# A change to a kernel

A Trainium2 kernel in Tile. Each change is traced through the code before it is run; then its result is given, and at the end why.

## The inputs

From the reference program:

~~~python
D_MODEL = 1024
BATCH = 1
SEQ = 512
DEPTH = 2
CHUNK = 64
N_META = 16
Q_BLOCK = 128
HEAD_DIM = 64
DIFF_WIDTH = D_MODEL // 2
FOX_WIDTH = D_MODEL - DIFF_WIDTH
DIFF_HEADS = DIFF_WIDTH // (2 * HEAD_DIM)
FOX_HEADS = FOX_WIDTH // HEAD_DIM
ROT_DIM = HEAD_DIM // 4
ROPE_THETA = 500000.0
RMS_EPS = 1e-6
SUBLN_EPS = 1e-5
COL_SIZES = (DIFF_WIDTH, DIFF_WIDTH, DIFF_WIDTH, DIFF_WIDTH,
             FOX_WIDTH, FOX_WIDTH, FOX_WIDTH, FOX_HEADS, FOX_WIDTH)
D_IN = 4 * DIFF_WIDTH + 4 * FOX_WIDTH + FOX_HEADS
DEPTH_2 = 1
MEM_LEN = 256
NSA_HEADS = 8
NSA_KV_HEADS = 2
NSA_GROUP = NSA_HEADS // NSA_KV_HEADS
SB_HEADS = 8
MIX_WIDTH = (NSA_HEADS + SB_HEADS) * HEAD_DIM
CMP_LEN = 32
CMP_STRIDE = 16
CMP_HIDDEN = 256
SEL_BLOCK = 64
SEL_TOPK = 16
WINDOW = 512
ROT_DIM_2 = HEAD_DIM // 4
MEM_HEADS = 4
D_FF = 2816
NORM_EPS = 1e-6
NEG = -1e30
FORCE_SCORE = 1e4
KV_W = NSA_KV_HEADS * HEAD_DIM
IN_COLS = sum(IN_SPLITS)
_drawn_inputs = setup_inputs
def setup_inputs(seed=0):
    out = dict(first_inputs(seed))
    for name, value in second_inputs(seed + 1).items():
        if name != "x":
            out[name + "_2"] = value
    return out
def setup_inputs(seed=0):
    import zlib
    import numpy as np
    out = dict(_drawn_inputs(seed))
    spreads = {}
    factors = {'forget_bias': 3.593,
     'subln_gain': 5.716,
     'nsa_q_norm_2': 8.0,
     'nsa_kc_norm_2': 8.0,
     'nsa_ks_norm_2': 8.0,
     'nsa_kw_norm_2': 8.0,
     'cmp_pos_k_2': 8.0,
     'cmp_pos_v_2': 3.254,
     'mem_x_norm_2': 8.0,
     'mem_kv_norm_2': 8.0,
     'mem_q_norm_2': 8.0,
     'mem_k_norm_2': 8.0,
     'ffn2_norm_2': 3.24}
    for name, (base, spread) in spreads.items():
        noise = np.random.default_rng([zlib.crc32(name.encode()), seed]).standard_normal(out[name].shape)
        drawn = base * np.exp(spread * noise) if base else spread * noise
        out[name] = __import__('jax').numpy.asarray(drawn.astype(out[name].dtype))
    for name, factor in factors.items():
        out[name] = (out[name] * factor).astype(out[name].dtype)
    return out
~~~

## The kernel

This version passes the check below. Parts that the changes do not touch are left out, as marked.

~~~python
import heapq
import math
from contextlib import ExitStack
import numpy as np
import concourse.bass as bass
import concourse.tile as tile
from concourse import mybir
from concourse.masks import make_identity
F32 = mybir.dt.float32
F32R = mybir.dt.float32r
BF16 = mybir.dt.bfloat16
I32 = mybir.dt.int32
AF = mybir.ActivationFunctionType
ALU = mybir.AluOpType
AX = mybir.AxisListType
PSUM = bass.MemoryType.PSUM
NEG = -1.0e30
AHEAD = 2
MEM_AB, MEM_STEP, MEM_PRI = 3000.0, 1289.1, 300
SB_FIRST = 1
PT_ACT = (0, 2)
RATIO1 = 2.6
LEFT0 = (9, 9, 9, 0, 0)
LEFT1 = (9, 4, 9, 9, 9)
RL0, RL1, ML0, ML1 = 1.5, 1.5, 2253.99, 2253.99
OPENS = (3, 2)
OPEN_B = 3
CMP_PRI = 300
ATT_PRI = 300
WIDE = (False, True)
EVP = 400
CMP_LAT, MIN_STEP, MIN_STEP2 = 1210.79, 2253.99, 642.83
RAW, W32 = 2, 2
PS_MM, PS_S, PS_T = 3, 2, 2
LAT_EV, LAT_AB, LAT_BC, LAT_RS, LAT_SQ, LAT_HN = 1198.41, 4638.24, 1494.88, 2534.34, 1669.91, 4000.0
RATIO, RATIO_NSA, RATIO_SB = 2.6, 1.3, 1.63
T = 512
NM = 16
TT = T + NM
KD = 8
SEG1 = [(0, 264), (264, 528)]
SEG2 = [(0, 512)]
SEGX = [(16, 528)]
XT = [(NM + 128 * t, 128) for t in range(4)]
FREQS = [1.0, 0.1939227432012558, 0.03760603070259094, 0.007292664609849453,
         0.0014142135623842478, 0.00027424818836152554, 5.3182957344688475e-05,
         1.0313385246263351e-05]
UNITS = [("d", i) for i in range(4)] + [("f", i) for i in range(4)]
COLS = {"dq": 0, "dk": 512, "dv": 1024, "dg": 1536, "fq": 2048, "fk": 2560, "fv": 3072, "fg": 3592}
GA0 = (0, 2, 2, 1, 1, 0, 0, 2)
GA1 = (0, 2, 2, 1, 1, 0, 0, 2)
MEM_AT = (3, 5)
ROUNDS = ((0, 8), (8, 8), (16, 6))
# ... lines 54 to 59 stand in the diff
def shape_constants():
    half = 8
    inv = (1.0 / (np.float32(500000.0) ** (np.arange(0, 16, 2, dtype=np.float32) / np.float32(16)))).astype(np.float32)
    ang = np.arange(TT, dtype=np.float32)[:, None] * inv[None, :]
    rope = np.zeros((128, 2, TT), np.float32)
    rope[:, 0] = 1.0
    for b in (0, 64):
        rope[b:b + half, 0] = np.cos(ang).T
        rope[b + half:b + 2 * half, 0] = np.cos(ang).T
        rope[b:b + half, 1] = -np.sin(ang).T
        rope[b + half:b + 2 * half, 1] = np.sin(ang).T
    i = np.arange(128)[:, None]
    j = np.arange(128)[None, :]
    mask = np.zeros((128, 3, 128), np.float32)
    mask[:, 0][(j // 64) > (i // 64)] = NEG
    mask[:, 1][j > i] = NEG
    mask[:, 2][j >= i] = NEG
    tq = np.arange(T).reshape(4, 128).T
    n = np.arange(32)
    ok = (16 * n + 31)[None, None, :] <= tq[:, :, None]
    ok[:, :, 31] = False
    cmpm = np.zeros((128, 2, 4, 32), np.float32)
    cmpm[:, 0] = ok
    cmpm[:, 1] = np.where(ok, 0.0, NEG)
    sel = np.zeros((128, 8, 128), np.float32)
    for g in range(3):
        for h in range(8):
            sel[32 * g + h, h] = 1.0
    freq = np.broadcast_to(np.asarray(FREQS, np.float32), (128, 8))
    parts = {"rope": rope, "mask": mask, "cmp": cmpm, "sel": sel, "freq": freq}
    return np.ascontiguousarray(np.concatenate([parts[n].reshape(128, -1) for n, _ in CONSTS], axis=1))
def layer_order(l):
    o = []
    gates = [(u + "g", i) for u, i in UNITS]
    for n, (u, i) in enumerate(UNITS):
        o += [(u + x, i) for x in "vkq"]
        for _ in range((GA0, GA1)[l][n]):
            o.append(gates.pop(0))
    return o + [("o", d) for d in range(KD)]
class Stream:
    def __init__(self, net, pool, plan, ahead):
        self.net, self.pool, self.plan, self.ahead = net, pool, plan, ahead
        self.at = 0
        self.ready = {}
        self.used = 0
    def fill(self, n):
        nc = self.net.nc
# ... lines 107 to 118 left out
    def get(self, key, ahead=None):
        self.fill(self.used + 1 + (self.ahead if ahead is None else ahead))
        k, hi, lo = self.ready.pop(self.used)
        assert k == key, (k, key)
        self.used += 1
        return hi, lo
def weight_plan(A):
    plan = []
    def cut(key, src, cols, rows=None):
        r0, r1 = rows or (0, src.shape[0])
        plan.append((key, [src[r0:r1, cols[0]:cols[1]]], (r1 - r0) // 128, cols[1] - cols[0]))
# ... lines 130 to 166 left out
    for half in range(2):
        for c in range(2):
            rows, cols = 128 * half, slice(512 * c, 512 * c + 512)
            plan.append((("mix", "oa", half, c), [wo[r + rows:r + rows + 128, cols] for r in (0, 256)], 2, 512))
# ... lines 171 to 176 left out
class Prep:
    def __init__(self, net, gain, a, b):
        self.net, self.gain, self.a, self.b = net, gain, a, b
        self.X = [None] * KD
        self.ready = False
        self.R = None
    def split(self, d, a=None, b=None):
        net, n = self.net, self.b - self.a
        a, b = a or 0, b or n
        if a == 0:
            self.X[d] = net.parts_of(net.xp, f"x{d}", n)
        net.split(tuple(x[:, a:b] for x in self.X[d]), net.h[d][:, self.a + a:self.a + b], self.gain[:, d:d + 1])
class Net:
    def __init__(self, ctx, tc, A, out):
        self.ctx, self.tc, self.nc, self.A, self.out = ctx, tc, tc.nc, A, out
        self.cp = ctx.enter_context(tc.tile_pool(name="const", bufs=1))
        self.hp = ctx.enter_context(tc.tile_pool(name="resid", bufs=1))
        self.xp = ctx.enter_context(tc.tile_pool(name="xparts", bufs=1))
        self.small = ctx.enter_context(tc.tile_pool(name="small", bufs=6))
# ... lines 196 to 202 left out
    def ps_mm(self):
        return self.psum.tile([128, 512], F32, tag="mm", name="mm", bufs=PS_MM)
    def ps_s(self):
# ... lines 206 to 210 left out
    def at(self, delay, fn):
        self.seq += 1
        heapq.heappush(self.events, (self.clock + delay, self.seq, fn))
# ... lines 214 to 256 left out
    def dense(self, ps, m, W, c0, X, seg, ks=None):
# ... lines 258 to 261 left out
        for k in range(*(ks or (0, nk))):
            xh, xl = X(k)
# ... lines 264 to 268 left out
    def dense_tok(self, ps, Ws, c0, n, X, t0):
        k, nk = 0, sum(W[0].shape[1] for W in Ws)
        for hi, lo in Ws:
            for kk in range(hi.shape[1]):
                xh, xl = (x[:, t0:t0 + 128] for x in X(k))
# ... lines 274 to 279 left out
    def parts(self, key, n=2):
        return [self.ws.get(key + (k,)) for k in range(n)]
    def parts_of(self, pool, tag, n, bufs=1):
        return tuple(pool.tile([128, n], F32R, tag=tag + x, name=tag + x, bufs=bufs) for x in "hl")
    def split(self, dst, src, gain=None):
# ... lines 285 to 289 left out
        else:
            nc.scalar.activation(out=hi, in_=src, func=AF.Copy, scale=gain)
            self.ins.append(nc.vector.scalar_tensor_tensor(out=lo, in0=src, scalar=gain, in1=hi.bitcast(F32),
                                           op0=ALU.mult, op1=ALU.subtract).ins)
        return dst
    def stacks(self, pool, tag, shape, keys, bufs=2):
        S = [pool.tile([128, *shape], F32R, tag=f"{tag}{h}", name=f"{tag}{h}", bufs=bufs) for h in range(2)]
        return S, pool.tile([128, *shape], F32R, tag=tag + "l", name=tag + "l", bufs=bufs) if keys else None
    def stack(self, dst, src, cut):
        nc, v = self.nc, self.nc.vector
        S, L = dst
        for h in range(2):
            own, other = slice(64 * h, 64 * h + 64), slice(64 - 64 * h, 128 - 64 * h)
            hi = cut(S[h])[own]
            nc.scalar.activation(out=hi, in_=src[own], func=AF.Copy)
            if L is not None:
                v.tensor_copy(cut(S[h])[other], src[own])
            v.tensor_tensor(out=cut(S[h])[other] if L is None else cut(L)[own], in0=src[own], in1=hi.bitcast(F32),
                            op=ALU.subtract)
    def qk(self, out, Q, K, h, qc, kc, stop):
        own = slice(64 * h, 64 * h + 64)
        q = Q[0][h]
        self.mm(out, q[(slice(None), *qc)], K[0][h][(slice(None), *kc)], True, False)
        self.mm(out, q[(own, *qc)], K[1][(own, *kc)], False, stop)
    def rsqrt(self, dst, ms, n, p=128):
        v = self.nc.vector
        i = self.small.tile([128, n], I32, tag="rs_i", name="rs_i")
# ... lines 317 to 319 left out
        t, u, z = (self.small.tile([128, n], F32, tag=x, name=x)[:p] for x in ("rs_t", "rs_u", "rs_y"))
# ... lines 321 to 349 left out
    def setup(self):
# ... lines 351 to 371 left out
        with self.tc.tile_pool(name="setup", bufs=1) as sp:
# ... lines 373 to 375 left out
            xs.append(sp.tile([16, 1024], F32, name="xs4"))
# ... lines 377 to 395 left out
            pool = [self.ps_mm, self.ps_s]
            jk = sp.tile([128, 1024], F32, name="jk")
            def square(t):
                n = 128 if t < 4 else 16
                nc.scalar.activation(out=jk[:n], in_=xs[t][:n], func=AF.Square, accum_out=ms[:n, t:t + 1])
# ... lines 401 to 415 left out
            for nm, rows in (("final_gain", 8), ("ffn1_norm_2", 8), ("mix_norm_2", 8),
                             ("mem_x_norm_2", 8), ("mem_kv_norm_2", 8), ("ffn2_norm_2", 8), ("subln_gain", 2)):
                a = A[nm]
# ... lines 419 to 429 left out
            for i, nm in enumerate(("lambda_q1", "lambda_k1", "lambda_q2", "lambda_k2")):
                nc.sync.dma_start(lv[:, i, :], A[nm].rearrange("l d -> (l d)").partition_broadcast(128))
# ... lines 432 to 440 left out
            for nm, s in CONSTS[1:]:
                n = int(np.prod(s))
                cut[nm] = cst[:, o:o + n]
                o += n
            with self.tc.issue_after(self.ins[S_LATE]):
# ... lines 446 to 456 left out
                v.tensor_reduce(out=dots, in_=pr.rearrange("p a (l d) -> p a l d", l=2), axis=AX.X, op=ALU.add)
                nc.scalar.activation(out=dots, in_=dots, func=AF.Exp)
# ... lines 459 to 473 left out
    def norm_feed(self, P, d, a=0, b=None):
# ... lines 475 to 479 left out
        for i in range(1 if P.second is None else 2):
            kw = {} if i == 0 else {"scale": P.second[:, d:d + 1]}
# ... lines 482 to 494 left out
    def norm_end(self, P, token_r=None):
# ... lines 496 to 501 left out
        def sums():
            r = self.small.tile([128, 5], F32, tag="nr", name="nr", bufs=2)
            ms = self.small.tile([128, 5], F32, tag="nm_", name="nm_", bufs=2)
# ... lines 505 to 521 left out
            m2 = self.small.tile([128, 4], F32, tag="nm2_", name="nm2_", bufs=1)
            r2 = self.small.tile([128, 4], F32, tag="nr2", name="nr2", bufs=1)
# ... lines 524 to 539 left out
    def layer(self, l, P, nxt):
# ... lines 541 to 543 left out
        X, R = (lambda k: P.X[k]), P.R
        ws = self.ws
        with ExitStack() as st:
# ... lines 547 to 556 left out
            def evac(t, ps, kind, u, a, b):
# ... lines 558 to 565 left out
                nc.scalar.activation(out=t[:, a:b], in_=ps[:, :n], func=AF.Copy, scale=0.125 if kind == "q" else 1.0)
# ... lines 567 to 571 left out
            def proj(kind, u, i):
                W = ws.get((l, u + kind, i))
# ... lines 574 to 576 left out
                for seg in segs:
                    ps = (self.ps_s if first and kind in PK[l] else self.ps_mm)()
                    self.dense(ps, 128, W, 0, X, seg)
                    pend.append((ps, seg))
# ... lines 581 to 611 left out
            def scores(qT, kT, hh, t, mask, bias, tag, wide=False):
                q0, nq, n = geom(t)
                cuts = [(0, n)] if n <= 512 else [(0, n // 2), (n // 2, n)]
                P_ = ap.tile([128, TT], F32, tag=tag, name=tag, bufs=2)
                nm = self.small.tile([128, 2], F32, tag="nm", name="nm")
                ls = self.small.tile([128, 2], F32, tag="ls", name="ls")
                S = []
                for c, (a, b) in enumerate(cuts):
                    s = (self.ps_mm if wide and (c if len(cuts) == 2 else hh) else self.ps_s)()
                    S.append(s)
                    mms = []
                    w = b - a if nq < 128 else max(b - a, 256)
                    more = bias is not None or (b == n and mask is not None)
                    self.qk(s[:nq, :w], qT, kT, hh, [slice(q0, q0 + nq)], [slice(a, a + w)], not more)
                    if bias is not None:
                        mms.append((bias[:, :nq], self.ck[:, a:b], 0, b - a))
                    if b == n and mask is not None:
                        w = min(128, nq)
                        mms.append((self.identb[:nq, :nq], mask[:nq, :w], b - a - w, w))
                    for x, (lt, rh, o, w) in enumerate(mms):
                        self.mm(s[:nq, o:o + w], lt, rh, False, x == len(mms) - 1)
                    v.tensor_reduce(out=nm[:nq, c:c + 1], in_=s[:nq, :b - a], axis=AX.X, op=ALU.max, negate=True)
                if len(cuts) == 2:
                    v.tensor_tensor(out=nm[:nq, 0:1], in0=nm[:nq, 0:1], in1=nm[:nq, 1:2], op=ALU.min)
                for c, (a, b) in enumerate(cuts):
                    nc.scalar.activation(out=P_[:nq, a:b], in_=S[c][:nq, :b - a], func=AF.Exp, bias=nm[:nq, 0:1],
                                         accum_out=ls[:nq, c:c + 1])
                if len(cuts) == 2:
                    v.tensor_tensor(out=ls[:nq, 0:1], in0=ls[:nq, 0:1], in1=ls[:nq, 1:2], op=ALU.add)
                return P_, ls
# ... lines 642 to 645 left out
            def flip(P_, nq, t, dst):
# ... lines 647 to 650 left out
                for j in range(nb):
                    self.tr(ps[:, 128 * j:128 * j + nq], P_[:nq, NM + 128 * j:NM + 128 * j + 128])
                if nb == 4:
                    psm, o = self.ps_t(), 0
                self.tr(psm[:16, o:o + nq], P_[:nq, 0:NM])
# ... lines 656 to 662 left out
            def diff_unit(i, qT, kT, V, Vm):
                st = {"n": 0}
                On = ap.tile([128, 5, 128], F32, tag="On", name="On", bufs=1)
                ss = self.small.tile([128, 5], F32, tag="ss", name="ss")
                ri = self.small.tile([128, 5], F32, tag="ri", name="ri")
# ... lines 668 to 674 left out
                def a1(t):
# ... lines 676 to 679 left out
                    r1 = self.small.tile([128, 1], F32, tag="r1", name="r1")
                    v.reciprocal(out=r1[:nq], in_=l1[:nq, 0:1])
                    cc = self.small.tile([128, 1], F32, tag="cc", name="cc")
                    v.scalar_tensor_tensor(out=cc[:nq], in0=l0[:nq, 0:1], scalar=r1[:nq],
                                           in1=self.neglam[:nq, l:l + 1], op0=ALU.mult, op1=ALU.mult)
                    v.reciprocal(out=ri[:nq, c:c + 1], in_=l0[:nq, 0:1])
# ... lines 686 to 688 left out
                def b(t, P0):
                    _, nq, n = geom(t)
                    dst = flip_tiles(t)[0]
                    flip(P0, nq, t, dst)
                    self.at(LAT_BC, lambda: pv(t, *dst))
                def pv(t, PT, PTm):
# ... lines 695 to 703 left out
                    nc.scalar.activation(out=On[:nq, c, :], in_=o, func=AF.Copy, scale=ri[:nq, c:c + 1])
                    nc.scalar.activation(out=jk[:nq], in_=On[:nq, c, :], func=AF.Square, accum_out=ss[:nq, c:c + 1])
                    if t < 0:
                        del st["po"]
                    if t == 3:
                        rs = self.small.tile([128, 5], F32, tag="rss", name="rss")
                        v.tensor_scalar(out=ss, in0=ss, scalar1=1.0 / 128, scalar2=1e-5, op0=ALU.mult, op1=ALU.add)
                        self.rsqrt(rs, ss, 5)
                        for c in range(4):
                            nc.scalar.activation(out=On[:, c, :], in_=On[:, c, :], func=AF.Copy, scale=rs[:, c:c + 1])
# ... lines 714 to 717 left out
                def end():
# ... lines 719 to 722 left out
                    nc.scalar.activation(out=Or[:, NM:], in_=ps, func=AF.Copy, scale=self.subln[:, l:l + 1])
                    if not last:
                        ps = self.ps_t()
                        self.tr(ps[:, :16], On[:16, 4, :])
                        nc.scalar.activation(out=Or[:, :NM], in_=ps[:, :16], func=AF.Copy, scale=self.subln[:, l:l + 1])
# ... lines 728 to 731 left out
                for t in tiles:
                    out.append((cost("d", t), lambda t=t: a0(t)))
                    out.append((cost("d", t), lambda t=t: a1(t)))
                return out
            def fox_unit(i, qT, kT, V, Vm):
                st = {}
                Or = ap.tile([128, TT], F32, tag="O", name="Or", bufs=4)
                def a(t, hh):
                    _, nq, n = geom(t)
                    P_, ls = scores(qT, kT, hh, t, self.masks[:, 1], self.sel[:72, 2 * i + hh, :], f"P{hh}",
                                    i == 3 and WIDE[l])
                    rl = self.small.tile([128, 1], F32, tag="rl", name="rl")
                    v.reciprocal(out=rl[:nq], in_=ls[:nq, 0:1])
                    nc.scalar.activation(out=P_[:nq, :n], in_=P_[:nq, :n], func=AF.Copy, scale=rl[:nq])
                    self.at(LAT_AB, lambda: b(t, hh, P_))
                def b(t, hh, P_):
                    _, nq, n = geom(t)
                    if hh == 0:
                        st[t] = flip_tiles(t)
                    flip(P_, nq, t, st[t][hh])
                    if hh == 1:
                        self.at(LAT_BC, lambda: pv(t))
# ... lines 754 to 784 left out
            def gate(u, i):
                W = ws.get((l, u + "g", i))
                d = i + (4 if u == "f" else 0)
                sg = ap.tile([128, TT], F32, tag="G", name="G", bufs=3)
                for a, b in segs_q:
                    n = b - a
                    ps = self.ps_mm()
                    self.dense(ps, 128, W, 0, X, (a, b))
# ... lines 793 to 796 left out
                    nc.scalar.activation(out=th[:, :n], in_=g, func=AF.Tanh, scale=0.5)
# ... lines 798 to 824 left out
            def pump():
                if not state["q"]:
                    if state["next"] < len(UNITS) and UNITS[state["next"]] in units and \
                            (*UNITS[state["next"]], "v") in done and \
                            (UNITS[state["next"]][0] == "d" or done.get("ck")):
# ... lines 830 to 840 left out
            first = True
            gates = [(u, i) for u, i in UNITS]
            for n, (u, i) in enumerate(UNITS):
# ... lines 844 to 846 left out
                if first:
# ... lines 848 to 852 left out
                if first:
                    self.at(0.0, pump)
                    self.forget(l, ap, X, R)
                    done["ck"] = True
                    first = False
# ... lines 858 to 861 left out
            for group in [parts[:n0]] + [[x] for x in parts[n0:]]:
                open_ = []
                for d, s in group:
                    if s is segs_q[0]:
                        W = ws.get((l, "o", d), AHEAD if len(group) == 1 else group[-1][0] - d)
# ... lines 867 to 869 left out
                    open_.append((d, s, (self.ps_mm if len(open_) < 3 else self.ps_s)(), W))
# ... lines 871 to 878 left out
    def forget(self, l, pool, X, R):
# ... lines 880 to 883 left out
        for a, b in SEG1:
            ps = self.ps_mm()
            self.dense(ps, 8, self.ffw[l], 0, X, (a, b))
# ... lines 887 to 889 left out
        nc.scalar.activation(out=e, in_=e, func=AF.Exp, scale=-1.0)
        v.tensor_scalar(out=e, in0=e, scalar1=1.0, scalar2=None, op0=ALU.add)
        nc.scalar.activation(out=y, in_=e, func=AF.Ln)
        nc.scalar.activation(out=z, in_=y, func=AF.Exp, scale=-1.0)
# ... lines 894 to 906 left out
    def ffn(self, f, P, nxt, memory=None):
        nc, v = self.nc, self.nc.vector
        H = [h[:, NM:] for h in self.h]
        with ExitStack() as st:
            ap = st.enter_context(self.tc.tile_pool(name=f + "a", bufs=1))
            mem = self.memory_kv(st) if memory else None
            for r, (m0, n) in enumerate(ROUNDS):
                act = {}
                def up(m):
                    Wg, Wu = self.ws.get((f, "g", m)), self.ws.get((f, "u", m))
                    first = r == 0 and m in FS
                    pg = (self.ps_s if first else self.ps_mm)()
                    self.dense(pg, 128, Wg, 0, lambda k: P.X[k], (0, T))
                    self.wait(lambda: P.ready)
                    R = P.R[:, :T]
# ... lines 922 to 924 left out
                    nc.scalar.activation(out=th, in_=g, func=AF.Tanh, scale=0.5)
                    v.scalar_tensor_tensor(out=g, in0=th, scalar=1.0, in1=g, op0=ALU.add, op1=ALU.mult)
                    pu = (self.ps_s if first else self.ps_mm)()
                    self.dense(pu, 128, Wu, 0, lambda k: P.X[k], (0, T))
# ... lines 929 to 936 left out
                for d in range(KD):
                    W = self.ws.get((f, "d", r, d))
                    ps = self.ps_mm()
# ... lines 940 to 950 left out
    def head_norm(self, pool, x, p, nh, gain, rot):
        v = self.nc.vector
        sq = pool.tile([128, 8, 64], F32, tag="hn_sq", name="hn_sq", bufs=1)
        ss = self.small.tile([128, 8], F32, tag="hn_ss", name="hn_ss")
        rs = self.small.tile([128, 8], F32, tag="hn_rs", name="hn_rs")
        v.tensor_tensor(out=sq[:p, :nh], in0=x, in1=x, op=ALU.mult)
        v.tensor_reduce(out=ss[:p, :nh], in_=sq[:p, :nh], axis=AX.X, op=ALU.add)
# ... lines 958 to 997 left out
    def gain_row(self, pool, names, name, scale=None):
        g = pool.tile([128, len(names), 64], F32, name=name)
        for i, nm in enumerate(names):
            self.nc.sync.dma_start(g[:, i], self.A[nm].rearrange("l d -> (l d)").partition_broadcast(128))
        if scale is not None:
            self.nc.vector.tensor_scalar(out=g, in0=g, scalar1=scale, scalar2=None, op0=ALU.mult)
        return g
    def tables(self):
# ... lines 1006 to 1011 left out
        with self.tc.tile_pool(name="angles", bufs=1) as p:
# ... lines 1013 to 1021 left out
    def memory_kv(self, st):
# ... lines 1023 to 1030 left out
        X = [None] * KD
# ... lines 1032 to 1034 left out
        K = [p.tile([128, 4, 64], F32, name=f"K{t}") for t in range(2)]
        def load(d):
            if d < 2:
                nc.scalar.activation(out=jk, in_=ms[d], func=AF.Square, accum_out=sq[:, d:d + 1])
# ... lines 1039 to 1046 left out
            X[d] = self.split(self.parts_of(p, f"x{d}", 256), mT, self.g_memkv[:, d:d + 1])
# ... lines 1048 to 1050 left out
        def products(x):
            self.wait(lambda: X[KD - 1] is not None)
            Ws = self.parts(("mem", x))
            for t in range(2):
                ps = self.ps_mm()
                self.dense_tok(ps, Ws, 0, 256, lambda k: X[k], 128 * t)
                if x == "v":
                    nc.scalar.activation(out=self.mv[:, t, :], in_=ps[:, :256], func=AF.Copy, scale=r[:, t:t + 1])
                    continue
                nc.scalar.activation(out=K[t].rearrange("p a b -> p (a b)"), in_=ps[:, :256], func=AF.Copy,
                                     scale=r[:, t:t + 1])
                self.head_norm(p, K[t], 128, 4, gk[:, 0:1].to_broadcast([128, 4, 64]), None)
                def flip(t=t):
                    ps = self.ps_t()
                    for i in range(2):
                        self.tr(ps[:, 128 * i:128 * i + 128], K[t][:, 2 * i:2 * i + 2, :].rearrange("p a b -> p (a b)"))
# ... lines 1067 to 1070 left out
    def mixer(self, P, nxt):
# ... lines 1072 to 1074 left out
        X = lambda k: P.X[k]
        with ExitStack() as st:
# ... lines 1077 to 1090 left out
            qp = qst.enter_context(self.tc.tile_pool(name="mq", bufs=1, side="right"))
            cp = cst.enter_context(self.tc.tile_pool(name="cmp", bufs=1, side="right"))
# ... lines 1093 to 1097 left out
            for x in ("kc", "vc"):
                W = self.ws.get(("mix", x))
                ps = self.ps_mm()
                self.dense(ps, 128, W, 0, X, (0, T))
                pend.append((ps, cp.tile([128, T], F32, name=x)))
                if P.ready or x == "vc":
                    self.wait(lambda: P.ready)
                    for ps, c in pend:
                        v.tensor_tensor(out=c, in0=ps, in1=P.R[:, :T], op=ALU.mult)
                        cc.append(c)
# ... lines 1108 to 1123 left out
            for x, n, V in (("sel", 256, vS), ("win", 280, vW)):
                Ws = self.parts(("mix", x), 2 if x == "sel" else 3)
                o = 0 if x == "sel" else 2
                for t in range(4):
                    ps = self.ps_mm()
                    self.dense_tok(ps, Ws, 0, n, X, 128 * t)
                    nc.scalar.activation(out=kk[t][:, o:o + 2].rearrange("p a b -> p (a b)"), in_=ps[:, :128],
                                         func=AF.Copy, scale=rt[:, t:t + 1])
                    nc.scalar.activation(out=V[:, t, :], in_=ps[:, 128:256], func=AF.Copy, scale=rt[:, t:t + 1])
                    if x == "win":
                        nc.scalar.activation(out=gates[:, t, :], in_=ps[:, 256:280], func=AF.Copy,
                                             scale=rt[:, t:t + 1])
# ... lines 1136 to 1139 left out
            nc.scalar.activation(out=gates, in_=gates, func=AF.Exp, scale=-1.0)
            v.tensor_scalar(out=gates, in0=gates, scalar1=1.0, scalar2=None, op0=ALU.add)
            v.reciprocal(out=gates, in_=gates)
            for c in range(2):
                Ws = self.parts(("mix", "q", c))
                for t in range(4):
                    ps = self.ps_mm()
                    self.dense_tok(ps, Ws, 0, 256, X, 128 * t)
                    nc.scalar.activation(out=qs[t].rearrange("p (i a) d -> p i a d", a=2)[:, :, c, :],
                                         in_=ps[:, :256].rearrange("p (i d) -> p i d", i=4), func=AF.Copy,
                                         scale=rt[:, t:t + 1])
# ... lines 1151 to 1155 left out
            rh = self.small.tile([128, 4], F32, tag="rh", name="rh", bufs=1)
            v.tensor_scalar(out=rh, in0=rt, scalar1=0.5, scalar2=None, op0=ALU.mult)
            for c in range(2):
                Ws = self.parts(("sb", "v", c))
                for t in range(4):
                    ps = self.ps_mm()
                    self.dense_tok(ps, Ws, 0, 256, X, 128 * t)
                    nc.scalar.activation(out=vB[:, t, 256 * c:256 * c + 256], in_=ps[:, :256], func=AF.Copy,
                                         scale=rh[:, t:t + 1])
            sT = [qp.tile([128, T], F32, tag="qs", name="sT", bufs=4) for _ in range(2)]
            def cmp_products():
                for a in range(2):
                    ps = self.ps_s()
# ... lines 1169 to 1171 left out
            def cmp_scores(t):
                P_ = qp.tile([128, 8, 32], F32, tag="Pc", name="Pc", bufs=3)
                m, l = (self.small.tile([128, 8], F32, tag=x, name=x) for x in ("cm", "cl"))
# ... lines 1175 to 1179 left out
                v.tensor_tensor(out=P_, in0=ps[:, :256].rearrange("p (h n) -> p h n", h=8), in1=bc(self.cmpm[:, 1, t], 8),
                                op=ALU.add)
                v.tensor_reduce(out=m, in_=P_, axis=AX.X, op=ALU.max)
                v.tensor_tensor(out=P_, in0=P_, in1=bh(m), op=ALU.subtract)
                nc.scalar.activation(out=P_, in_=P_, func=AF.Exp)
                v.tensor_tensor(out=P_, in0=P_, in1=bc(self.cmpm[:, 0, t], 8), op=ALU.mult)
                v.tensor_reduce(out=l, in_=P_, axis=AX.X, op=ALU.add)
                v.tensor_scalar(out=l, in0=l, scalar1=1e-30, scalar2=None, op0=ALU.max)
                v.reciprocal(out=l, in_=l)
                gv = gates[:, t, :].rearrange("p (h b) -> p h b", b=3)
                v.tensor_tensor(out=l, in0=l, in1=gv[:, :, 0], op=ALU.mult)
                v.tensor_tensor(out=P_, in0=P_, in1=bh(l), op=ALU.mult)
                def cmp_flip():
                    ps = self.ps_t()
                    for a in range(2):
                        self.tr(ps[:, 128 * a:128 * a + 128], P_[:, 4 * a:4 * a + 4, :].rearrange("p a b -> p (a b)"))
# ... lines 1196 to 1200 left out
            sp = st.enter_context(self.tc.tile_pool(name="msb", bufs=1))
# ... lines 1202 to 1211 left out
            fp = st.enter_context(self.tc.tile_pool(name="mf", bufs=1))
            def sb_proj(i):
                for x in "kq":
                    W = self.ws.get(("sb", x, i))
                    ps = self.ps_mm()
                    self.dense(ps, 128, W, 0, X, (0, T))
# ... lines 1218 to 1224 left out
            def flip(P_, n, eng):
# ... lines 1226 to 1228 left out
                for j in range(nb):
                    self.tr(ps[:, 128 * j:128 * j + 128], P_[:, 128 * j:128 * j + 128])
# ... lines 1231 to 1243 left out
            def nsa_steps(i):
                st_ = {}
                def a(t, hf):
                    n = 128 * (t + 1)
                    hh = i + 4 * hf
                    w = max(n, 256)
                    nm, l = (self.small.tile([128, 2], F32, tag=x, name=x) for x in ("nm2", "l2"))
                    P_ = fp.tile([128, 2, T], F32, tag="P2", name="P2", bufs=3)
                    for b in range(2):
                        s = self.ps_s()
                        self.qk(s[:, :w], qT, kT, hf, [i, slice(128 * t, 128 * t + 128)], [b, slice(0, w)], False)
                        self.mm(s[:, n - 128:n], self.identb, self.masks[:, 1], False, True)
                        v.tensor_reduce(out=nm[:, b:b + 1], in_=s[:, :n], axis=AX.X, op=ALU.max, negate=True)
                        nc.scalar.activation(out=P_[:, b, :n], in_=s[:, :n], func=AF.Exp, bias=nm[:, b:b + 1],
                                             accum_out=l[:, b:b + 1])
                    v.reciprocal(out=l, in_=l)
                    v.tensor_tensor(out=l, in0=l, in1=gates[:, t, 3 * hh + 1:3 * hh + 3], op=ALU.mult)
                    for b in range(2):
                        if b:
                            nc.scalar.activation(out=P_[:, b, :n], in_=P_[:, b, :n], func=AF.Copy, scale=l[:, b:b + 1])
                        else:
                            v.tensor_scalar(out=P_[:, b, :n], in0=P_[:, b, :n], scalar1=l[:, b:b + 1], scalar2=None,
                                            op0=ALU.mult)
                        self.soon(LAT_AB + 900 * b, ATT_PRI, lambda b=b: fl(t, hf, b, P_, n))
                def fl(t, hf, b, P_, n):
                    if ("c", 3) not in done and (i or t):
                        self.soon(300.0, ATT_PRI, lambda: fl(t, hf, b, P_, n))
                        return
                    st_[t, hf, b] = flip(P_[:, b], n, b)
                    if hf == 1 and b == 1:
                        self.soon(LAT_BC, ATT_PRI, lambda: pv(t))
                def pv(t):
# ... lines 1276 to 1278 left out
                    qc = slice(128 * t, 128 * t + 128)
                    if "po" not in st_:
                        st_["po"] = self.ps_o()
                    po = st_["po"]
                    for b, V in enumerate((vS, vW)):
                        for j in range(t + 1):
                            for hf in range(2):
                                self.mm(po[64 * hf:64 * hf + 64, qc], V[:, j, 64 * hf:64 * hf + 64],
                                        st_[t, hf, b][:, j, :], b == 0 and j == 0, False)
# ... lines 1288 to 1293 left out
            def sb_steps(p):
                st_ = {}
                def a(t, hf):
                    n = 128 * (t + 1)
                    qc = slice(128 * t, 128 * t + 128)
                    rows = slice(64 * hf, 64 * hf + 64)
                    s = self.ps_s()
                    self.mm(s[:, :n], qS[p][rows, qc], kS[p][rows, :n], True, False)
                    self.mm(s[:, n - 128:n], self.identb, self.masks[:, 2], False, True)
                    P_ = fp.tile([128, 2, T], F32, tag="P2", name="P2", bufs=3)
                    th, c = P_[:, 0], P_[:, 1]
                    nc.scalar.activation(out=th[:, :n], in_=s[:, :n], func=AF.Tanh, scale=0.5)
                    sc = done["tp"].tile([128, T + 1], F32, tag="sc", name="sc", bufs=2)
                    v.memset(sc[:, n:n + 1], 1.0)
                    nc.scalar.activation(out=c[:, :n], in_=th[:, :n], func=AF.Copy, scale=-0.5, bias=0.5)
                    v.tensor_tensor_scan(out=sc[:, 0:n][:, ::-1], data0=c[:, :n][:, ::-1], data1=self.ones.to_broadcast([128, n]),
                                         initial=1.0, op0=ALU.mult, op1=ALU.mult)
                    v.scalar_tensor_tensor(out=th[:, :n], in0=th[:, :n], scalar=1.0, in1=sc[:, 1:n + 1],
                                           op0=ALU.add, op1=ALU.mult)
                    self.soon(LAT_AB + 500, ATT_PRI, lambda: fl(t, hf, th, n))
                def fl(t, hf, th, n):
                    st_[t, hf] = flip(th, n, 1)
                    if hf == 1:
                        self.soon(LAT_BC, ATT_PRI, lambda: pv(t))
                def pv(t):
                    qc = slice(128 * t, 128 * t + 128)
                    if "po" not in st_:
                        st_["po"] = self.ps_o()
                    po = st_["po"]
                    for j in range(t + 1):
                        for hf in range(2):
                            self.mm(po[64 * hf:64 * hf + 64, qc], vB[:, j, 128 * p + 64 * hf:128 * p + 64 * hf + 64],
                                    st_[t, hf][:, j, :], j == 0, j == t)
                    if t == 2 and p == 3:
                        st_["cat"] = cat_parts(done["tp"], f"ca{p}", po, 0, 384)
                    if t == 3:
                        catB[p] = cat_parts(done["tp"], f"ca{p}", po, 384 if p == 3 else 0, T, st_.get("cat"))
# ... lines 1331 to 1362 left out
            def get_from(cat, half):
                def get(k):
                    self.wait(lambda: 2 * half + k in cat)
                    return cat[2 * half + k]
                return get
            for half in range(2):
                for d in range(KD):
                    if d % 4 == 0:
                        W = self.ws.get(("mix", "oa", half, d // 4))
                    ps = self.ps_mm()
                    self.dense(ps, 128, W, 128 * (d % 4), get_from(catA, half), (0, T))
                    v.tensor_tensor(out=H[d], in0=ps, in1=H[d], op=ALU.add)
            for group in [range(OPEN_B)] + [[d] for d in range(OPEN_B, KD)]:
                open_ = []
                for d in group:
                    if d % 2 == 0:
                        W = self.ws.get(("mix", "ob", d // 2), 1 if d < OPEN_B else None)
                    open_.append((d, self.ps_mm(), W))
# ... lines 1381 to 1387 left out
    def compress(self, cp, qp, cc, kcT, vcr, gc, rotc, done):
# ... lines 1389 to 1401 left out
        for i in range(2):
            KX = cp.tile([128, 2, 8, 2, 32], F32, tag="KX", name="KX", bufs=2)
            KXs.append(KX)
# ... lines 1405 to 1424 left out
        def hidden(c):
            if c == 0:
                acc.append(self.ps_s())
# ... lines 1428 to 1443 left out
            nc.scalar.activation(out=y, in_=y, func=AF.Tanh, scale=math.sqrt(2.0 / math.pi))
# ... lines 1445 to 1476 left out
                    v.tensor_copy(kcT[64 * r:64 * r + 64, hh], ps[64 * hh:64 * hh + 64, :32])
            done["kc"] = True
        return hidden
    def memory_operands(self):
        nc, v = self.nc, self.nc.vector
        self.mst = ExitStack()
        p = self.mst.enter_context(self.tc.tile_pool(name="mo", bufs=1, side="right"))
        w, hi, lo = (p.tile([128, KD, 256], t, name=x) for x, t in (("mw", F32), ("mwh", F32R), ("mwl", F32R)))
        for k in range(2):
            part = slice(4 * k, 4 * k + 4)
            nc.sync.dma_start(w[:, part], self.A["mem_wq_2"][0, 512 * k:512 * k + 512].rearrange("(k p) c -> p k c", p=128))
            nc.scalar.activation(out=hi[:, part], in_=w[:, part], func=AF.Copy)
            v.tensor_tensor(out=lo[:, part], in0=w[:, part], in1=hi[:, part].bitcast(F32), op=ALU.subtract)
        self.mW = (hi, lo)
        self.mK = self.stacks(p, "mk", [2, 256], True, 1)
        self.stack(self.mK, self.mkT, lambda x: x)
    def memory(self, P, nxt):
        nc, v = self.nc, self.nc.vector
        H = [h[:, NM:] for h in self.h]
        X = lambda k: P.X[k]
        with ExitStack() as st:
            ap = st.enter_context(self.tc.tile_pool(name="ca", bufs=1))
            K = self.mK
            if SQB:
                nxt.squares = (ap, SQB)
            Q = self.stacks(ap, "mq", [2, T], False, 1)
            rq = ap.tile([128, 2, 4, 2], F32, name="rq")
            pair = ap.tile([128, 2], F32, name="pair")
            ch, cl = (ap.tile([128, 2, T], F32R, name=x) for x in ("mh", "ml"))
            done = {}
            st_ = {}
            v.memset(pair, 0.0)
            for h in range(2):
                v.memset(pair[64 * h:64 * h + 64, h:h + 1], 1.0)
            def first(fn):
                def f():
                    with self.tc.high_priority(offset=MEM_PRI):
                        fn()
                return f
            def squares(i, sq):
                ss = self.ps_t()
                for t in range(4):
                    self.mm(ss[:, 2 * t:2 * t + 2], sq[:, 128 * t:128 * t + 128], pair, True, True)
                self.wait(lambda: P.ready)
                ms = self.small.tile([128, 4, 2], F32, tag="mms", name="mms", bufs=2)
                v.scalar_tensor_tensor(out=ms, in0=ss[:, :8].rearrange("p (t a) -> p t a", t=4), scalar=1.0 / 64,
                                       in1=P.eps.unsqueeze(2).to_broadcast([128, 4, 2]),
# ... lines 1524 to 1547 stand in the diff
                    for j in range(2):
                        self.tr(ps[:, 256 * h + 128 * j:256 * h + 128 * j + 128], P_[:, h, 128 * j:128 * j + 128])
                PT = ap.tile([128, 2, 2, 128], F32, tag="PTc", name="PTc", bufs=4)
                (nc.scalar.copy if i else v.tensor_copy)(PT.rearrange("p a b c -> p (a b c)"), ps)
                self.at(LAT_BC, first(lambda: pv(t, i, PT)))
            def pv(t, i, PT):
                qc = slice(128 * t, 128 * t + 128)
                ps = self.ps_o()
                for j in range(2):
                    for h in range(2):
                        self.mm(ps[64 * h:64 * h + 64, :128],
                                self.mv[:, j, 128 * i + 64 * h:128 * i + 64 * h + 64], PT[:, h, j], j == 0, j == 1)
                nc.scalar.copy(ch[:, i, qc], ps[:, :128])
                v.tensor_tensor(out=cl[:, i, qc], in0=ps[:, :128], in1=ch[:, i, qc].bitcast(F32), op=ALU.subtract)
                done[t, i] = True
            for i in range(2):
                ps = self.ps_mm()
                self.dense(ps, 128, self.mW, 128 * i, X, (0, T))
                sq = ap.tile([128, T], F32, tag="msq", name="msq", bufs=2)
# ... lines 1567 to 1573 stand in the diff
                    return
                a(*todo.pop(0))
                if todo:
                    self.at(MEM_STEP, first(pump))
            self.at(LAT_EV, first(pump))
            Ws = [self.ws.get(("mem", "o", 0)), self.ws.get(("mem", "o", 1), 0)]
            def get(c, last):
                def f(k):
                    self.wait(lambda: all((t, k) in done for t in range(2 * c, 2 * c + 2)))
                    return ch[:, k], cl[:, k]
                return f
            for c in range(2):
                for d in range(KD):
                    W = Ws[d // 4]
                    ps = self.ps_mm()
                    seg = (256 * c, 256 * c + 256)
                    self.dense(ps, 128, W, 128 * (d % 4), get(c, d == KD - 1), seg)
                    hd = H[d][:, seg[0]:seg[1]]
                    v.tensor_tensor(out=hd, in0=ps[:, :256], in1=hd, op=ALU.add)
                    self.norm_feed(nxt, d, *seg)
            self.norm_end(nxt)
        self.mst.close()
    def store(self, d):
        nc = self.nc
        def flip():
            ps = self.ps_t()
            for t in range(4):
                self.tr(ps[:, 128 * t:128 * t + 128], self.h[d][:, NM + 128 * t:NM + 128 * t + 128])
            o = self.tp.tile([128, 4, 128], F32, tag="o", name="o", bufs=2)
            nc.scalar.copy(o.rearrange("p a b -> p (a b)"), ps)
            nc.sync.dma_start(self.out[0, :, 128 * d:128 * d + 128].rearrange("(t p) c -> p t c", p=128), o)
        self.at(LAT_EV, flip)
    def run(self):
        P = self.setup()
        P1 = self.norm_begin(self.g_l[1], 0, TT)
        self.layer(0, P, P1)
        gg = self.cp.tile([128, 8], F32, name="gg")
        self.nc.vector.tensor_tensor(out=gg, in0=self.g_final, in1=self.g_ffn1, op=ALU.mult)
        P2 = self.norm_begin(gg, NM, TT, self.g_final)
        self.layer(1, P1, P2)
        self.bp.release()
        self.tables()
        P3 = self.norm_begin(self.g_mix, NM, TT)
        P3.token_r = self.rt[:, 0]
        self.ffn("ffn1", P2, P3, True)
        P4 = self.norm_begin(self.g_memx, NM, TT)
        P4.spread = False
# ... lines 1621 to 1645 left out
~~~

## The check

Each version is built for the chip and then run in the instruction-level simulator with its race detector on. The run must end, and the outputs must be finite and agree with the reference within bounds. A version can fail by a data race, a semaphore race, a deadlock, NaN or inf, wrong values, a read of memory that it has not written, or a refusal by the build. The simulator fills memory that was never written with NaN and refuses most reads of bytes that still belong to an earlier tile. Tile gives a tile its slot at its first write; tiles of one tag take their slots in the order in which the code first writes them, while other ready work may be reordered; a deadlock over slots is found when the kernel is built.

## Change 1, to the kernel above

~~~diff
--- before.py
+++ after.py
@@ -54,6 +54,7 @@
 S_LATE = 12
 SQB = 0
 FS = (0,)
+MEM_MM = ((2, 0), (2, 1), (3, 0))
 PK = ("v", "v")
 CONSTS = (("rope", (2, TT)), ("mask", (3, 128)), ("cmp", (2, 4, 32)), ("sel", (8, 128)), ("freq", (8,)))
 ROPE = 2 * TT
@@ -1524,24 +1525,31 @@
                                        op0=ALU.mult, op1=ALU.add)
                 self.rsqrt(rq[:, i].rearrange("p t h -> p (t h)"), ms.rearrange("p t a -> p (t a)"), 8)
                 done["r", i] = True
-            def a(t, i):
-                nm, l = (self.small.tile([128, 2], F32, tag=x, name=x) for x in ("nm2", "l2"))
-                P_ = ap.tile([128, 2, 256], F32, tag="Pm", name="Pm", bufs=4)
+            def a(t0, i):
+                nm = ap.tile([128, 2, 2], F32, tag="nmm", name="nmm", bufs=4)
+                st_["n"] = st_.get("n", 0) + 1
                 S = []
-                st_["n"] = st_.get("n", 0) + 1
                 for h in range(2):
-                    s = (self.ps_s if st_["n"] % 2 else self.ps_mm)()
+                    s = (self.ps_mm if (st_["n"], h) in MEM_MM else self.ps_s)()
                     S.append(s)
-                    self.qk(s[:, :256], Q, K, h, [i, slice(128 * t, 128 * t + 128)], [i, slice(0, 256)], True)
-                    v.tensor_reduce(out=nm[:, h:h + 1], in_=s[:, :256], axis=AX.X, op=ALU.max, negate=True)
-                v.tensor_tensor(out=nm, in0=nm, in1=rq[:, i, t], op=ALU.mult)
-                for h in range(2):
-                    nc.scalar.activation(out=P_[:, h], in_=S[h][:, :256], func=AF.Exp, bias=nm[:, h:h + 1],
-                                         scale=rq[:, i, t, h:h + 1], accum_out=l[:, h:h + 1])
-                v.reciprocal(out=l, in_=l)
-                for h in range(2):
-                    v.tensor_scalar(out=P_[:, h], in0=P_[:, h], scalar1=l[:, h:h + 1], scalar2=None, op0=ALU.mult)
-                self.at(MEM_AB, first(lambda: b(t, i, P_)))
+                    for u in range(2):
+                        t = t0 + u
+                        self.qk(s[:, 256 * u:256 * u + 256], Q, K, h, [i, slice(128 * t, 128 * t + 128)],
+                                [i, slice(0, 256)], True)
+                    v.tensor_reduce(out=nm[:, :, h], in_=s.rearrange("p (t k) -> p t k", t=2), axis=AX.X, op=ALU.max,
+                                    negate=True)
+                v.tensor_tensor(out=nm, in0=nm, in1=rq[:, i, t0:t0 + 2], op=ALU.mult)
+                for u in range(2):
+                    t = t0 + u
+                    l = self.small.tile([128, 2], F32, tag="l2", name="l2")
+                    P_ = ap.tile([128, 2, 256], F32, tag="Pm", name="Pm", bufs=4)
+                    for h in range(2):
+                        nc.scalar.activation(out=P_[:, h], in_=S[h][:, 256 * u:256 * u + 256], func=AF.Exp,
+                                             bias=nm[:, u, h:h + 1], scale=rq[:, i, t, h:h + 1], accum_out=l[:, h:h + 1])
+                    v.reciprocal(out=l, in_=l)
+                    for h in range(2):
+                        v.tensor_scalar(out=P_[:, h], in0=P_[:, h], scalar1=l[:, h:h + 1], scalar2=None, op0=ALU.mult)
+                    self.at(MEM_AB + 500 * u, first(lambda t=t, P_=P_: b(t, i, P_)))
             def b(t, i, P_):
                 ps = self.ps_t()
                 for h in range(2):
@@ -1567,7 +1575,7 @@
                 nc.scalar.activation(out=sq, in_=ps, func=AF.Square)
                 self.stack((Q[0], None), ps, lambda x: x[:, i])
                 self.at(LAT_EV, first(lambda i=i, sq=sq: squares(i, sq)))
-            todo = [(t + u, i) for t in (0, 2) for i in range(2) for u in range(2)]
+            todo = [(t, i) for t in (0, 2) for i in range(2)]
             def pump():
                 if ("r", todo[0][1]) not in done:
                     self.at(200.0, first(pump))
~~~

### Trace

1. The diff, hunk by hunk.
- Hunk 1 adds `MEM_MM = ((2, 0), (2, 1), (3, 0))`, pairs of (call number, head) that choose PSUM tag "mm" over the `ps_s` tag.
- Hunk 2 rewrites `a` for two query tiles `t0`, `t0 + 1` per call. `nm` becomes `[128, 2, 2]` in pool `ap`, new tag "nmm", bufs 4. Each score tile `s` is filled in two halves of 256 columns. One `tensor_reduce` per head covers both halves. `l` and `P_` (tag "Pm", bufs 4) are made once per `u`. `b` is scheduled at `MEM_AB + 500 * u`.
- Hunk 3 shortens `todo` to (0,0), (0,1), (2,0), (2,1).

2. Score indices. Call 1 (t0=0, i=0): u=0 writes `s[:, 0:256]` from queries 0:128, u=1 writes `s[:, 256:512]` from queries 128:256. Call 3 (t0=2, i=0) and call 4 (t0=2, i=1) use queries 256:384 and 384:512, inside `[2, T]` with T=512. Keys are `[i, slice(0, 256)]` of `[2, 256]`. All eight (t, i) pairs reach `b`, so every `done[t, i]` awaited by `get` gets set. `ps_mm` is `[128, 512]` fp32. The shape line of `ps_s` is left out; `nsa_steps` writes `s[:, :w]` with w=512 at t=3, so 512 columns exist. One bank is 512 fp32, and each matmul writes 256 of them.

3. Does the second group in the bank spoil the first? `qk` issues `self.mm(..., True, False)` then `self.mm(..., False, stop)`. For u=1 the first matmul clears the written-bits of the whole bank. The Trainium skill, "PSUM — Partial Sum Buffer", states that this clears bits and not data, and that matmuls start and complete in program order. The u=0 group ends with `stop` True before u=1 begins, and nothing adds to columns 0:256 afterwards. The u=1 second matmul adds onto columns 256:512, whose bits its own first matmul set. The two groups are never open together, so both sums stand.

4. Row tiles in one bank. Per head the sequence is a 128-row matmul, a 64-row one on `own`, a 128-row one, a 64-row one on the same `own`. The hazard named in that page concerns different row tiles writing one bank at once. Here each neighbour pair shares the rows `own`, since the full matmul spans all 128. The heads with disjoint halves, 0:64 and 64:128, go to separate tiles `S[0]` and `S[1]`, hence separate banks.

5. The reduce. `s.rearrange("p (t k) -> p t k", t=2)` is `[128, 2, 256]`; max over X gives `[128, 2]`, matching `nm[:, :, h]`, which has step 2 elements of fp32, element-aligned SBUF. The one tensor input is PSUM on VectorE, which is legal. All 512 columns are written by the four matmuls before it, and its read of the tile depends on them. After h=0 and h=1 all four elements of `nm` are written, before `tensor_tensor` reads it.

6. Layout of the scale. `rq` is `[128, 2, 4, 2]`, filled as `"p t h -> p (t h)"`. `rq[:, i, t0:t0 + 2]` is `[128, 2, 2]` in (t, h) order; `nm` is (u, h). For call 4, u=1, h=0: bias `nm[:, 1, 0:1]` = −max · `rq[:, 1, 3, 0]`, scale `rq[:, 1, 3, 0:1]`, input `S[0][:, 256:512]`. The exponent is rq·(s − max) ≤ 0 with rq positive, so `l` ≥ 1 and the reciprocal is finite. Both inputs start at partition 0. `pump` tests `("r", todo[0][1]) not in done`, so `rq[:, i]` is written in trace order before any call reads it.

7. Closures. `lambda t=t, P_=P_: b(t, i, P_)` binds the loop values; `i` is a parameter of `a`. `first` calls `fn()` with no arguments, leaving the defaults in force.

8. Score-tag slots, `PS_S` = 2. Uses: call 1 takes two, call 2 none, call 3 one (h=1), call 4 two. A tile is released after its two Exps. Call 3's tile needs a call-1 slot, freed by call-1 Exps. Call 4 h=0 takes the other call-1 slot; h=1 needs call 3's, freed by call 3's Exps, which do not depend on call 4. Within a call the `nm` multiply needs both tiles live: two of two slots at most.

9. "mm" slots, `PS_MM` = 3. The two projection tiles are read by Square and `stack` and free at once. Next, the output loop creates `ps = self.ps_mm()` for c=0, d=0 and calls `get` for k=0, which waits for `done[0,0]` and `done[1,0]`. The tile takes its slot at its first write, after that wait, then stays open until k=1 has `done[0,1]`, `done[1,1]`. The wait body and the inside of `dense` are left out. With call 1 at time τ: calls due at about τ, τ+2143, τ+4286, τ+6429; `b(0,0)` τ+3854, `b(1,0)` τ+4354, `pv(1,0)` τ+7063. Calls 2 and 3 therefore write their three "mm" tiles first. If call 2 is delayed by the "r" test so that the output tile opens earlier, it holds one slot and call 2 needs two: three of three. Call 3's tile then waits for call 2's Exps, which need only "Pm" slots freed by `b(0,0)`, `b(1,0)` or still unused. No cycle forms.

10. "Pm" slots, bufs 4. Call 1 takes tiles 1 and 2, call 2 tiles 3 and 4. Call 3 at about τ+4286 wants tiles 5 and 6 while `b(1,0)` is due only at about τ+4354. Can that deadlock? Tile 5's Exp waits for tile 1's release, that is the four transposes of `b(0,0)`. Those need `P_` 1, finished in call 1, and a `ps_t` slot, and depend on nothing from call 3. Ready work may be reordered, so the transposes go ahead of the waiting Exp. Their `ps_t` slot is freed by the copy into "PTc", which for i=0 is on VectorE and needs a free "PTc" slot, four unused. Call 4 wants tiles 7 and 8, freed by `b(0,1)` and `b(1,1)`, which need call 2's results and `ps_t` slots released by the copies of `b(0,0)` and `b(1,0)`. Call 4's h=1 matmuls wait on call 3's Exps, which wait on `b(0,0)` and `b(1,0)` alone. First writes of `ps_t` follow b order: (0,0), (1,0), (0,1), (1,1), then those of calls 3 and 4, and each depends on earlier calls only. "PTc" tile 5 waits for `pv(0,0)`, whose `ps_o` tile is released by its own copy and subtract. The chain is acyclic.

11. Small tags and space. "l2" has bufs 6 with eight tiles; tile 7 (call 4) needs tile 1, released by call 1's multiplies. "nmm" has four tiles for four slots, each 16 bytes per partition before padding, a small growth. No PSUM tag gains a bank. No explicit semaphore was removed; every order comes from tile dependencies.

12. Weighing. Indices, written-bits, operand legality and reads-after-writes all close. The riskiest new access is the second accumulation group at `s[:, 256:512]`, closed by `qk` ending each group before the next `True, False` matmul. The main remaining risk is a slot deadlock over "Pm" at build, which step 10 finds acyclic. The version is expected to pass.

Verdict before the run: it passes the check (chance of passing: 77 in 100).

### Result

The version passed the check.

## Why change 1 passed

A near version failed with a data race:

~~~text
PsumBankConflict: PSUM bank conflict (core 0): PE WRITE(s_15931) and the earlier PE WRITE(s_15931) both use PSUM bank 6, partitions 0-31, and nothing orders them: the earlier instruction is PE instruction #8781 and engine PE is only synchronized with PE instructions through #8776. PSUM collision: two Tensor Engine matmuls from different row tiles (stationary operands at SBUF partitions 0 and 64, tiling mode 64x128) write the same PSUM bank quadrant (partitions 0-127 and 0-127) without ordering. The PE array runs different row tiles of one tiling mode concurrently; on trn2 this is NRT error 1004 (PSUM_COLLISION) at 4 or more fp32 columns per matmul and silently wrong sums at 1-2 columns.
[cut]
~~~

From that version to this one (the hunks that bear on the fault; 2 others are left out):

~~~diff
--- before.py
+++ after.py
@@ -1526,21 +1526,29 @@
                 self.rsqrt(rq[:, i].rearrange("p t h -> p (t h)"), ms.rearrange("p t a -> p (t a)"), 8)
                 done["r", i] = True
-            def a(t, i):
-                nm, l = (self.small.tile([128, 2], F32, tag=x, name=x) for x in ("nm2", "l2"))
-                P_ = ap.tile([128, 2, 256], F32, tag="Pm", name="Pm", bufs=4)
+            def a(t0, i):
+                nm = ap.tile([128, 2, 2], F32, tag="nmm", name="nmm", bufs=4)
                 st_["n"] = st_.get("n", 0) + 1
-                s = (self.ps_mm if st_["n"] in MEM_MM else self.ps_s)()
+                S = []
                 for h in range(2):
-                    self.qk(s[:, 256 * h:256 * h + 256], Q, K, h, [i, slice(128 * t, 128 * t + 128)],
-                            [i, slice(0, 256)], True)
-                v.tensor_reduce(out=nm, in_=s.rearrange("p (h k) -> p h k", h=2), axis=AX.X, op=ALU.max, negate=True)
-                v.tensor_tensor(out=nm, in0=nm, in1=rq[:, i, t], op=ALU.mult)
-                for h in range(2):
-                    nc.scalar.activation(out=P_[:, h], in_=s[:, 256 * h:256 * h + 256], func=AF.Exp, bias=nm[:, h:h + 1],
-                                         scale=rq[:, i, t, h:h + 1], accum_out=l[:, h:h + 1])
-                v.reciprocal(out=l, in_=l)
-                for h in range(2):
-                    v.tensor_scalar(out=P_[:, h], in0=P_[:, h], scalar1=l[:, h:h + 1], scalar2=None, op0=ALU.mult)
-                self.at(MEM_AB, first(lambda: b(t, i, P_)))
+                    s = (self.ps_mm if (st_["n"], h) in MEM_MM else self.ps_s)()
+                    S.append(s)
+                    for u in range(2):
+                        t = t0 + u
+                        self.qk(s[:, 256 * u:256 * u + 256], Q, K, h, [i, slice(128 * t, 128 * t + 128)],
+                                [i, slice(0, 256)], True)
+                    v.tensor_reduce(out=nm[:, :, h], in_=s.rearrange("p (t k) -> p t k", t=2), axis=AX.X, op=ALU.max,
+                                    negate=True)
+                v.tensor_tensor(out=nm, in0=nm, in1=rq[:, i, t0:t0 + 2], op=ALU.mult)
+                for u in range(2):
+                    t = t0 + u
+                    l = self.small.tile([128, 2], F32, tag="l2", name="l2")
+                    P_ = ap.tile([128, 2, 256], F32, tag="Pm", name="Pm", bufs=4)
+                    for h in range(2):
+                        nc.scalar.activation(out=P_[:, h], in_=S[h][:, 256 * u:256 * u + 256], func=AF.Exp,
+                                             bias=nm[:, u, h:h + 1], scale=rq[:, i, t, h:h + 1], accum_out=l[:, h:h + 1])
+                    v.reciprocal(out=l, in_=l)
+                    for h in range(2):
+                        v.tensor_scalar(out=P_[:, h], in0=P_[:, h], scalar1=l[:, h:h + 1], scalar2=None, op0=ALU.mult)
+                    self.at(MEM_AB + 500 * u, first(lambda t=t, P_=P_: b(t, i, P_)))
             def b(t, i, P_):
                 ps = self.ps_t()
~~~

The weak point is the choice of what shares a score bank in `a`. The second matmul of `qk` has its stationary operand on 64 rows only, `q[(own, *qc)]` with `own = slice(64 * h, 64 * h + 64)`, so head 0 and head 1 are different row tiles.

The rule comes from the Trainium skill, "PSUM — Partial Sum Buffer": two TensorE writes from different row tiles of one tiling mode may not reach one bank quadrant at once, and software must order them. The message states the same rule.

The near version made one `s` before `for h in range(2):` and wrote both heads into `s[:, 256 * h:256 * h + 256]`. Its message names stationary operands at partitions 0 and 64, tiling mode 64x128, both writing `s_15931` in bank 6. Among the printed writers of that `s`, only the second `qk` matmul of head 0 and that of head 1 have 64-row stationary operands at partitions 0 and 64. The 128-row matmul issued between them was not counted as ordering.

This version creates `s` inside the head loop, `s = (self.ps_mm if (st_["n"], h) in MEM_MM else self.ps_s)()`, and packs two query tiles of one head, `s[:, 256 * u:256 * u + 256]`. Both 64-row matmuls into a bank use the same `own`. The kernel before the change was protected by the same per-head tile. A chip run: not run.

The trace in hindsight. Step 4 decided it: heads on rows 0:64 and 64:128 go to separate tiles `S[0]` and `S[1]`, the separation the near version lacked. Its remark on neighbour pairs sharing rows is not what protects, since the near version had that interleaving and failed. Step 12 ranked the second accumulation group as riskiest rather than the row tiles. Step 2 inferred the width of `ps_s` from `nsa_steps`; step 9 rested on the left-out `wait` and `dense` bodies; step 10 on the left-out definitions of `ps_t` and `ps_o` (only `PS_T` = 2 is printed). The build succeeded, which settles the slot-deadlock doubt over "Pm", "mm" and the score tag.

To carry over. When a change packs several matmul outputs into one PSUM tile, list the start partition and row count of each stationary operand that writes it. Matmuls of one tiling mode from different row tiles, such as partitions 0 and 64, that write the same PSUM bank quadrant need separate PSUM tiles or explicit ordering.
